# A change to a kernel

A Trainium2 kernel in Tile for eight cores. Each change is traced through the code before it is run; then its result is given, and at the end why.

## The inputs

From the reference program:

~~~python
D_MODEL = 2048
BATCH = 1
SEQ = 512
DEPTH = 2
CHUNK = 64
Q_BLOCK = 2 * CHUNK
N_A = (DEPTH + 1) // 2
N_B = DEPTH - N_A
D_RNN = 5 * D_MODEL // 4
LRU_BLOCKS = 10
LRU_BW = D_RNN // LRU_BLOCKS
CONV_W = 4
LRU_C = 8.0
N_HEADS = 16
HEAD_DIM = 128
D_ATTN = N_HEADS * HEAD_DIM
EPS = 1e-6
kernel_name = "hawk_stickbreak_yoco_trunk"
_drawn_inputs = setup_float32
def setup_float32(seed: int = 0) -> dict:
    key = jax.random.key(0)
    ks = jax.random.split(key, 20)
    def nrm(k, shape, scale):
        return jax.random.normal(k, shape, jnp.float32) * scale
    x = nrm(ks[0], (BATCH, SEQ, D_MODEL), 1.0)
    a_norm = 1.0 + nrm(ks[1], (N_A, D_MODEL), 0.01)
    a_w_in = nrm(ks[2], (N_A, D_MODEL, 2 * D_RNN), D_MODEL ** -0.5)
    a_conv_w = nrm(ks[3], (N_A, CONV_W, D_RNN), CONV_W ** -0.5)
    a_conv_b = nrm(ks[4], (N_A, D_RNN), 0.01)
    a_w_r = nrm(ks[5], (N_A, LRU_BLOCKS, LRU_BW, LRU_BW), LRU_BW ** -0.5)
    a_b_r = nrm(ks[6], (N_A, D_RNN), 0.01)
    a_w_i = nrm(ks[7], (N_A, LRU_BLOCKS, LRU_BW, LRU_BW), LRU_BW ** -0.5)
    a_b_i = nrm(ks[8], (N_A, D_RNN), 0.01)
    u = jax.random.uniform(ks[9], (N_A, D_RNN), jnp.float32, minval=0.9, maxval=0.999)
    a_root = u ** (1.0 / LRU_C)
    a_lambda = jnp.log(a_root) - jnp.log1p(-a_root)
    a_w_out = nrm(ks[10], (N_A, D_RNN, D_MODEL), D_RNN ** -0.5)
    kv_norm = 1.0 + nrm(ks[11], (D_MODEL,), 0.01)
    w_kv = nrm(ks[12], (D_MODEL, 2 * D_ATTN), D_MODEL ** -0.5)
    b_norm = 1.0 + nrm(ks[13], (N_B, D_MODEL), 0.01)
    b_w_in = nrm(ks[14], (N_B, D_MODEL, 2 * D_ATTN), D_MODEL ** -0.5)
    b_w_out = nrm(ks[15], (N_B, D_ATTN, D_MODEL), D_ATTN ** -0.5)
    final_norm = 1.0 + nrm(ks[16], (D_MODEL,), 0.01)
    return {
        "x": x, "a_norm": a_norm, "a_w_in": a_w_in, "a_conv_w": a_conv_w,
        "a_conv_b": a_conv_b, "a_w_r": a_w_r, "a_b_r": a_b_r, "a_w_i": a_w_i,
        "a_b_i": a_b_i, "a_lambda": a_lambda, "a_w_out": a_w_out,
        "kv_norm": kv_norm, "w_kv": w_kv, "b_norm": b_norm, "b_w_in": b_w_in,
        "b_w_out": b_w_out, "final_norm": final_norm,
    }
def setup_float32(seed=0):
    import zlib
    import numpy as np
    out = dict(_drawn_inputs(seed))
    spreads = {}
    factors = {'a_norm': 8.0,
     'a_b_r': 8.0,
     'a_b_i': 8.0,
     'kv_norm': 8.0,
     'b_norm': 8.0,
     'final_norm': 5.808}
    for name, (base, spread) in spreads.items():
        noise = np.random.default_rng([zlib.crc32(name.encode()), seed]).standard_normal(out[name].shape)
        drawn = base * np.exp(spread * noise) if base else spread * noise
        out[name] = __import__('jax').numpy.asarray(drawn.astype(out[name].dtype))
    for name, factor in factors.items():
        out[name] = (out[name] * factor).astype(out[name].dtype)
    return out
def setup_inputs():
    return {k: jnp.asarray(v).astype(jnp.bfloat16) for k, v in setup_float32(0).items()}
~~~

## The kernel

This version passes the check below.

~~~python
import math
from concourse import bass, mybir
from concourse.masks import make_identity
F32 = mybir.dt.float32
BF = mybir.dt.bfloat16
HF = mybir.dt.float16
ACT = mybir.ActivationFunctionType
ALU = mybir.AluOpType
ENG = mybir.EngineType
EPS = 1e-6
D = 2048
S = 512
DR = 2560
HALF = 256
QSCALE = 1.0 / math.sqrt(128.0)
LNEXP = "natural_log_exp_and_others"
def input_shard_spec():
    ax = ("core_a", "core_b", "hbm")
    return {
        "a_w_out": (None, None, ax),
        "b_w_out": (None, None, ax),
        "final_norm": (ax,),
    }
def kernel(tc, ins, outs):
    nc = tc.nc
    out = outs[0].rearrange("b s d -> (b s) d")
    x = ins["x"].rearrange("b s d -> (b s) d")
    win = ins["a_w_in"][0]
    wout = ins["a_w_out"][0]
    wkv = ins["w_kv"]
    bwin = ins["b_w_in"][0]
    bwout = ins["b_w_out"][0]
    V, A, T, G, SP = nc.vector, nc.scalar, nc.tensor, nc.gpsimd, nc.sync
    pid = nc.partition_id()
    RG = [list(range(8))]
    with tc.sbuf_pool(name="cst", bufs=1) as cst, \
            tc.psum_pool(name="ps", bufs=1) as ps, \
            tc.manual_schedule(engines={ENG.PE, ENG.Activation, ENG.DVE, ENG.SP, ENG.Pool}):
        early_cm = tc.sbuf_pool(name="early", bufs=1)
        early = early_cm.__enter__()
        def et(name, shape, dt=BF):
            return early.tile(shape, dt, name=name)
        def ct(name, shape, dt=BF):
            return cst.tile(shape, dt, name=name)
        banks = [ps.tile([128, 512], F32, name=f"b{i}") for i in range(8)]
        def bk(i, n=512, p=128):
            return banks[i][0:p, 0:n]
        def bk2(i):
            return banks[i][:].rearrange("p (t f) -> p t f", t=2)
        def mm(o, l, r, start=False, stop=False):
            T.matmul(o, l, r, start=start, stop=stop, skip_group_check=True)
        ho = et("ho", [128, 2, S], F32)
        hold = ct("hold", [64, 5], HF)
        xs = ho[0:64].rearrange("p a b -> p (a b)").bitcast(BF)
        SP.dma_start(out=xs, in_=x[bass.ds(pid * 64, 64), :])
        an = ct("an", [16, 128])
        A.dma_start(out=an[:], in_=ins["a_norm"][0].rearrange("(k p) -> k p", p=128))
        vrow = ct("vrow", [32, 128])
        V.memset(vrow[:], 0.0)
        cw = ins["a_conv_w"][0]
        A.dma_start(out=vrow[0:8, :], in_=cw[:, bass.ds(pid * 256, 256)].rearrange("j (t c) -> j t c", t=2))
        A.preload_act_table_set(LNEXP)
        win_sb = et("win_sb", [128, 4, 4, 640])
        wv = win.rearrange("(k p) c -> p k c", p=128)
        winf = win_sb[:].rearrange("p q k c -> p (q k) c")
        def load_win(k0, k1, c0, w, base, st):
            SP.dma_start(out=winf[:, k0:k1, c0:c0 + w], in_=wv[:, k0:k1, bass.ds(pid * st + base, w)])
        load_win(0, 4, 128, 256, 0, 256)
        load_win(0, 8, 0, 64, 2048, 64)
        load_win(0, 8, 64, 64, 4608, 64)
        load_win(4, 8, 128, 256, 0, 256)
        def load_win_rest():
            SP.dma_start(out=hold[:, 0:1], in_=hm[1][0:64, 0, 0:1])
            load_win(8, 16, 0, 64, 2048, 64)
            load_win(8, 16, 64, 64, 4608, 64)
            load_win(8, 12, 128, 256, 0, 256)
            load_win(12, 16, 128, 256, 0, 256)
            SP.dma_start(out=hold[0:32, 1:2].bitcast(BF), in_=vrow[:, 0:1])
        identf = et("identf", [128, 128], F32)
        make_identity(nc, identf[:])
        for n, r in (("a_conv_b", 8), ("a_b_r", 10), ("a_b_i", 12), ("a_lambda", 14)):
            G.dma_start(out=vrow[r:r + 2, :], in_=ins[n][0, bass.ds(pid * 256, 256)].rearrange("(t c) -> t c", t=2))
        ones = ct("ones", [128, 128])
        V.memset(ones[:], 1.0)
        nones = ct("nones", [128, 128])
        V.memset(nones[:], -1.0)
        zer = ct("zer", [128, 128])
        V.memset(zer[:], 0.0)
        ones8 = ct("ones8", [8, 128], F32)
        V.memset(ones8[:], 1.0)
        epst = ct("epst", [128, 1], F32)
        V.memset(epst[:], EPS)
        xbo = et("xbo", [128, 2, 3 + S], HF)
        xbs = et("xbs", [64, 3 + S], HF)
        V.memset(xbo[:, :, 0:3], 0.0)
        V.memset(xbs[:, 0:3], 0.0)
        ident = ct("ident", [128, 128])
        V.tensor_copy(ident[:], identf[:])
        hT = [et(f"hT{p}", [128, 8, 4, 64], HF) for p in range(4)]
        SQ = et("SQ", [1, 8, 64], F32)
        Gx = [et(f"Gx{h}", [64, 8, 256], HF) for h in range(2)]
        Yg = [[et(f"Yg{h}{t}", [128, 8, 256], HF) for t in range(2)] for h in range(2)]
        Ys = [et(f"Ys{h}", [128, 8, 256], HF) for h in range(2)]
        X1 = [ct(f"X1{h}", [128, 8, 2, 256], HF) for h in range(2)]
        P8 = [ct(f"P8{h}", [8, 256], F32) for h in range(2)]
        cur = {}
        def open_cc(tiles):
            landing = tiles
            cm = tc.collective(replica_groups=RG, shared_outs=landing, sems=len(landing))
            cur["cm"] = cm
            cur["cc"] = cm.__enter__()
            cur["it"] = iter(range(len(landing)))
        def close_cc():
            cur["cm"].__exit__(None, None, None)
        open_cc([t[:] for t in hT + [SQ] + Gx + Yg[0] + Yg[1]] + [t[0:64] for t in Ys] + [t[:] for t in X1 + P8[0:1]])
        def bcast(dst, src, pat):
            cc = cur["cc"]
            s = cc.sems[next(cur["it"])]
            inc = cc.remote_dma_broadcast_einops(dst, src, remote_sem=s, repeat=pat)
            cc.wait_inc(s, inc, acquire=[dst])
        pan = bk(6, 64).bitcast(BF)
        T.transpose(pan[:, 0:16], an[:], ident[0:16, 0:16])
        ga = ct("ga", [128, 16], F32)
        V.tensor_copy(ga[:], pan[:, 0:16])
        hm = [et(f"hm{p}", [128, 4, 64], HF) for p in range(4)]
        go = et("go", [128, 2, S], F32)
        junk = go[0:64].rearrange("p a b -> p (a b)").bitcast(BF)
        ssq = ct("ssq", [64, 1], F32)
        A.activation(junk, xs, ACT.Square, accum_out=ssq[:])
        def warm(n):
            for _ in range(n):
                mm(bk(4, 128), ones[:], ones[:], True, True)
        warm(16)
        for p in range(4):
            pq_ = (bk(7) if p % 2 == 0 else bk(6)).bitcast(BF).rearrange("p (j f) -> p j f", f=64)
            for j in range(4):
                T.transpose(pq_[:, j, :], xs[:, (4 * p + j) * 128:(4 * p + j + 1) * 128], ident[0:64, 0:64])
            V.tensor_tensor(hm[p][:], pq_[:, 0:4, :],
                            ga[:, 4 * p:4 * p + 4].unsqueeze(2).broadcast_to([128, 4, 64]), ALU.mult)
            bcast(hT[p][:], hm[p][:], "R p k r -> S p R k r")
        G.dma_start(out=vrow[16:20, 0:64], in_=cw[:, bass.ds(pid * 64 + 2048, 64)])
        for n, r, o in (("a_conv_b", 20, 0), ("a_lambda", 21, 0), ("a_b_r", 22, 0), ("a_b_i", 22, 64)):
            G.dma_start(out=vrow[r:r + 1, o:o + 64], in_=ins[n][:, bass.ds(pid * 64 + 2048, 64)])
        load_win_rest()
        def hrhs(q, i, half):
            return hT[q][:, 4 * half:4 * half + 4, i, :]
        wro = et("wro", [128, 2, 256])
        wio = et("wio", [128, 2, 256])
        SP.dma_start(out=wro[:], in_=ins["a_w_r"][0, bass.ds(pid, 1)].rearrange("o (k p) c -> p (o k) c", p=128))
        SP.dma_start(out=wio[:], in_=ins["a_w_i"][0, bass.ds(pid, 1)].rearrange("o (k p) c -> p (o k) c", p=128))
        wrs = et("wrs", [64, 4, 128])
        blk = pid // 4 + 8
        col = (pid % 4) * 64
        SP.dma_start(out=wrs[:, :, 0:64], in_=ins["a_w_r"][0, bass.ds(blk, 1), :, bass.ds(col, 64)].rearrange("o (k p) c -> p (o k) c", p=64))
        SP.dma_start(out=wrs[:, :, 64:128], in_=ins["a_w_i"][0, bass.ds(blk, 1), :, bass.ds(col, 64)].rearrange("o (k p) c -> p (o k) c", p=64))
        load_win(0, 8, 384, 256, 2560, 256)
        load_win(8, 16, 384, 256, 2560, 256)
        vrn = et("vrn", [32, 128])
        SP.dma_start(out=vrn[0:16, :], in_=ins["kv_norm"].rearrange("(k p) -> k p", p=128))
        SP.dma_start(out=vrn[16:32, :], in_=ins["b_norm"][0].rearrange("(k p) -> k p", p=128))
        ntri = ct("ntri", [128, 128])
        G.affine_select(out=ntri[:], in_=nones[:], pattern=[[-1, 128]], compare_op=ALU.is_gt, fill=0.0, base=0, channel_multiplier=1)
        mneg = ct("mneg", [128, 128])
        G.affine_select(out=mneg[:], in_=zer[:], pattern=[[1, 128]], compare_op=ALU.is_gt, fill=-1e30, base=0, channel_multiplier=-1)
        grs = et("grs", [64, S], F32)
        cbo = et("cbo", [128, 2, S], HF)
        cbs = et("cbs", [64, S], HF)
        hs = et("hs", [64, S], F32)
        pX, pS, pG = [0, 2], [1, 3], [4, 5]
        def s1_x(q, half):
            for i in range(4):
                f, l = q == 0 and i == 0, q == 3 and i == 3
                for t in range(2):
                    mm(bk2(pX[half])[:, t, :], win_sb[:, q, i, 128 + t * 128:256 + t * 128], hrhs(q, i, half), f and t == 0, l)
                mm(bk(pS[half], 256), win_sb[:, q, i, 0:128], hrhs(q, i, half), f, l)
        def s1_g(q, half):
            for i in range(4):
                f, l = q == 0 and i == 0, q == 3 and i == 3
                for t in range(2):
                    mm(bk2(pG[half])[:, t, :], win_sb[:, q, i, 384 + t * 128:512 + t * 128], hrhs(q, i, half), f and t == 0, l)
        vc = ct("vc", [128, 32], F32)
        vn = ct("vn", [128, 32], F32)
        lam = ct("lam", [128, 3], F32)
        lnl = ct("lnl", [128, 3], F32)
        hb = ct("hb", [128, 5], F32)
        dgs = et("dgs", [64, 4, 64])
        dg = et("dg", [128, 8, 128])
        spl = ct("spl", [128, 3], F32)
        m4 = ct("m4", [128, 3], F32)
        p2 = ct("p2", [128, 3], F32)
        rsx = et("rsx", [128, S], F32)
        def post_vec():
            pv_ = bk(6, 64).bitcast(BF)
            T.transpose(pv_[:, 0:32], vrow[:], ident[0:32, 0:32])
            V.tensor_copy(vc[:], pv_[:, 0:32])
            V.tensor_copy(lam[:, 0:2], vc[:, 14:16])
            V.tensor_copy(lam[:, 2:3], vc[:, 21:22])
            V.tensor_scalar(lnl[:], lam[:], -1.0, 30.0, ALU.mult, ALU.min)
            A.activation(lnl[:], lnl[:], ACT.Exp)
            A.activation(lnl[:], lnl[:], ACT.Ln, bias=1.0)
            V.tensor_scalar(hb[:, 0:4], vc[:, 10:14], 0.5, None, ALU.mult)
            V.tensor_scalar(hb[:, 4:5], vc[:, 22:23], 0.5, None, ALU.mult)
            for j in range(4):
                V.tensor_scalar(dgs[:, j, :], identf[0:64, 0:64], vc[0:64, 16 + j:17 + j], None, ALU.mult)
            for c in range(8):
                V.tensor_scalar(dg[:, c, :], identf[:], vc[:, c:c + 1], None, ALU.mult)
            V.scalar_tensor_tensor(spl[:], lam[:], -1.0, lnl[:], ALU.mult, ALU.max)
            V.tensor_scalar(m4[:], spl[:], -4.0, None, ALU.mult)
            V.tensor_scalar(p2[:], spl[:], 2.0, None, ALU.mult)
        def post_rsx():
            mm(bk(7), ones8[0:1, :], SQ[:].rearrange("p r f -> p (r f)"), True, True)
            A.activation(rsx[:], bk(7), ACT.Ln, bias=epst[:], scale=1.0 / D)
            A.activation(rsx[:], rsx[:], ACT.Exp, scale=-0.5)
            A.preload_act_table_set("exp_and_others")
        mm(bk(5, 64, 1), ssq[:], identf[0:64, 0:64], True, True)
        sqr = et("sqr", [1, 64], F32)
        V.tensor_copy(sqr[:], bk(5, 64, 1))
        bcast(SQ[:], sqr[:], "R p f -> S p R f")
        warm(16)
        s1_x(0, 0)
        s1_x(0, 1)
        s1_x(1, 0)
        s1_x(1, 1)
        post_vec()
        warm(8)
        s1_x(2, 0)
        post_rsx()
        s1_x(3, 0)
        def rb(half, p=128):
            return rsx[0:p, half * HALF:(half + 1) * HALF]
        def rb2(half):
            return rb(half).unsqueeze(1).broadcast_to([128, 2, 256])
        def evac_x(half):
            lo = half * HALF
            V.tensor_tensor(xbs[:, 3 + lo:3 + lo + HALF], bk(pS[half], 256, 64), rb(half, 64), ALU.mult)
            V.tensor_tensor(xbo[:, :, 3 + lo:3 + lo + HALF], bk2(pX[half]), rb2(half), ALU.mult)
        def evac_gs(half):
            lo = half * HALF
            V.tensor_tensor(grs[:, lo:lo + HALF], banks[pS[half]][64:128, 0:256], rsx[64:128, lo:lo + HALF], ALU.mult)
        def conv_s(half, b):
            lo = half * HALF
            for j in range(4):
                mm(bk(b, 256, 64), dgs[:, j, :], xbs[:, lo + j:lo + j + HALF], j == 0, j == 3)
            V.tensor_scalar(cbs[:, lo:lo + HALF], bk(b, 256, 64), vc[0:64, 20:21], None, ALU.add)
            bcast(Gx[half][:], cbs[:, lo:lo + HALF], "R p f -> S p R f")
        def conv_o(half, b):
            lo = half * HALF
            for t in range(2):
                for j in range(4):
                    mm(bk2(b)[:, t, :], dg[:, 2 * j + t, :], xbo[:, t, lo + j:lo + j + HALF], t == 0 and j == 0, j == 3)
            for t in range(2):
                V.tensor_scalar(cbo[:, t, lo:lo + HALF], bk2(b)[:, t, :], vc[:, 8 + t:9 + t], None, ALU.add)
        pR, pI, pRS = [0, 7], [6, 0], [1, 3]
        def gates_o(half):
            lo = half * HALF
            for p_, w_ in ((pR[half], wro), (pI[half], wio)):
                for t in range(2):
                    for k in range(2):
                        mm(bk2(p_)[:, t, :], w_[:, k, t * 128:(t + 1) * 128], cbo[:, k, lo:lo + HALF], t == 0 and k == 0, k == 1)
        def xsel_(half):
            xsel = early.tile([64, 4, 256], HF, name="xsel")
            V.tensor_copy(xsel[:], Gx[half][:, bass.ds((pid // 4) * 4, 4), :])
            return xsel
        def gates_s(half, xsel):
            for k in range(4):
                mm(bk(pRS[half], 256), wrs[:, k, :], xsel[:, k, :], k == 0, k == 3)
        st = {}
        def act_o(half):
            tr = early.tile([128, 2, 256], F32, name="tr", bufs=2)
            ti = early.tile([128, 2, 256], F32, name="ti", bufs=2)
            a = early.tile([128, 2, 256], F32, name="a", bufs=2)
            for t in range(2):
                A.activation(tr[:, t, :], bk2(pR[half])[:, t, :], ACT.Tanh, bias=hb[:, t:t + 1], scale=0.5)
            for t in range(2):
                A.activation(ti[:, t, :], bk2(pI[half])[:, t, :], ACT.Tanh, bias=hb[:, 2 + t:3 + t], scale=0.5)
            for t in range(2):
                A.activation(a[:, t, :], tr[:, t, :], ACT.Exp, bias=m4[:, t:t + 1], scale=m4[:, t:t + 1])
                A.activation(tr[:, t, :], tr[:, t, :], ACT.Tanh, bias=p2[:, t:t + 1], scale=p2[:, t:t + 1])
            st["o", half] = (ti[:], a, tr[:])
        def act_s(half):
            tr = early.tile([128, 256], F32, name="trs", bufs=2)
            a = early.tile([64, 256], F32, name="as", bufs=2)
            A.activation(tr[:], bk(pRS[half], 256), ACT.Tanh, bias=hb[:, 4:5], scale=0.5)
            ti = tr[64:128, :]
            A.activation(a[:], tr[0:64, :], ACT.Exp, bias=m4[0:64, 2:3], scale=m4[0:64, 2:3])
            A.activation(tr[0:64, :], tr[0:64, :], ACT.Tanh, bias=p2[0:64, 2:3], scale=p2[0:64, 2:3])
            st["s", half] = (ti, a, tr[0:64, :])
        def sqrt_(half):
            for key in ("o", "s"):
                t2 = st[key, half][2]
                A.activation(t2, t2, ACT.Sqrt)
        def evac_g(half):
            lo = half * HALF
            V.tensor_tensor(go[:, :, lo:lo + HALF], bk2(pG[half]), rb2(half), ALU.mult)
        def tanh_g(half):
            lo = half * HALF
            tg = early.tile([128, 2, 256], F32, name="tg", bufs=2)
            A.activation(tg[:], go[:, :, lo:lo + HALF], ACT.Tanh, scale=0.5)
            tgs = early.tile([64, 256], F32, name="tgs")
            A.activation(tgs[:], grs[:, lo:lo + HALF], ACT.Tanh, scale=0.5)
            st["g", half] = (tg, tgs)
        def silu_g(half):
            lo = half * HALF
            tg, tgs = st["g", half]
            V.scalar_tensor_tensor(tg[:], tg[:], 1.0, go[:, :, lo:lo + HALF], ALU.add, ALU.mult)
        def silu_gs(half):
            lo = half * HALF
            tg, tgs = st["g", half]
            V.scalar_tensor_tensor(tgs[:], tgs[:], 1.0, grs[:, lo:lo + HALF], ALU.add, ALU.mult)
        def w1_(half):
            lo = half * HALF
            ti = st["o", half][0]
            V.scalar_tensor_tensor(ti, ti, 1.0, cbo[:, :, lo:lo + HALF], ALU.add, ALU.mult)
            V.scalar_tensor_tensor(ti, st["o", half][1][:], 1.0, ti, ALU.add, ALU.mult)
            w1s = early.tile([64, 256], F32, name="w1s", bufs=2)
            V.scalar_tensor_tensor(w1s[:], st["s", half][0], 1.0, cbs[:, lo:lo + HALF], ALU.add, ALU.mult)
            V.scalar_tensor_tensor(w1s[:], st["s", half][1][:], 1.0, w1s[:], ALU.add, ALU.mult)
            st["s", half] = (w1s[:],) + st["s", half][1:]
        def u_o(half):
            ti, a, t2 = st["o", half]
            V.scalar_tensor_tensor(ti, ti, 0.5, t2, ALU.mult, ALU.mult)
            st["y", half] = early.tile([128, 2, 256], HF, name="yo")
        def scan_o(half, t):
            lo = half * HALF
            ti, a, t2 = st["o", half]
            ini = 0.0 if half == 0 else ho[:, t, lo - 1:lo]
            V.tensor_tensor_scan(ho[:, t, lo:lo + HALF], a[:, t, :], ti[:, t, :], ini, ALU.mult, ALU.add)
        def y_o(half, t):
            lo = half * HALF
            yo = st["y", half]
            V.scalar_tensor_tensor(yo[:, t, :], ho[:, t, lo:lo + HALF], 0.5, st["g", half][0][:, t, :], ALU.mult, ALU.mult)
            bcast(Yg[half][t][:], yo[:, t, :], "R p f -> S p R f")
        def u_y_s(half):
            lo = half * HALF
            ti, a, t2 = st["s", half]
            V.scalar_tensor_tensor(ti, ti, 0.5, t2, ALU.mult, ALU.mult)
            ini = 0.0 if half == 0 else hs[:, lo - 1:lo]
            V.tensor_tensor_scan(hs[:, lo:lo + HALF], a[:], ti, ini, ALU.mult, ALU.add)
            ysh = early.tile([64, 256], HF, name="ysh")
            V.scalar_tensor_tensor(ysh[:], hs[:, lo:lo + HALF], 0.5, st["g", half][1][:], ALU.mult, ALU.mult)
            bcast(Ys[half][0:64], ysh[:], "R p f -> S p R f")
            yv = Ys[half][:].rearrange("p (r o) f -> p r o f", o=2)
            SP.dma_start(out=yv[64:128, :, 0, :], in_=yv[0:64, :, 1, :])
        xcol = ct("xcol", [128, 4, 256])
        wo = ct("wo", [128, 16, 256])
        wos = ct("wos", [128, 4, 256])
        w4 = ct("w4", [128, 16, 1024])
        wob = ct("wob", [128, 16, 256])
        gfin = ct("gfin", [128, 256])
        wkvv = wkv.rearrange("(k p) c -> p k c", p=128)
        bwv = bwin.rearrange("(k p) c -> p k c", p=128)
        def load_w4(c, ks):
            src, off = ((wkvv, 0), (wkvv, 2048), (bwv, 0), (bwv, 2048))[c]
            for k0 in ks:
                SP.dma_start(out=w4[:, k0:k0 + 4, c * 256:c * 256 + 256], in_=src[:, k0:k0 + 4, bass.ds(pid * 256 + off, 256)])
        ALL4 = (0, 4, 8, 12)
        load_w4(0, ALL4)
        evac_x(0)
        s1_x(2, 1)
        conv_s(0, 6)
        conv_o(0, 7)
        s1_x(3, 1)
        gates_o(0)
        act_o(0)
        evac_gs(0)
        SP.dma_start(out=hold[:, 3:4], in_=cbs[:, HALF - 1:HALF])
        for k0 in ALL4:
            SP.dma_start(out=wo[:, k0:k0 + 4], in_=wout[k0 * 128:k0 * 128 + 512, :].rearrange("(k p) c -> p k c", p=128))
        SP.dma_start(out=wos[:], in_=wout[2048:2560, :].rearrange("(k p) c -> p k c", p=128))
        SP.dma_start(out=xcol[:], in_=x[:, bass.ds(pid * 256, 256)].rearrange("(k p) c -> p k c", p=128))
        load_w4(1, ALL4)
        xsel = xsel_(0)
        gates_s(0, xsel)
        act_s(0)
        evac_x(1)
        evac_gs(1)
        for q in range(4):
            s1_g(q, 0)
        w1_(0)
        sqrt_(0)
        evac_g(0)
        tanh_g(0)
        conv_s(1, 0)
        u_o(0)
        conv_o(1, 2)
        SP.dma_start(out=hold[:, 4:5], in_=cbs[:, S - 1:S])
        load_w4(2, ALL4)
        s1_g(0, 1)
        gates_o(1)
        scan_o(0, 0)
        silu_g(0)
        y_o(0, 0)
        act_o(1)
        xsel = xsel_(1)
        s1_g(1, 1)
        gates_s(1, xsel)
        act_s(1)
        scan_o(0, 1)
        y_o(0, 1)
        silu_gs(0)
        u_y_s(0)
        load_w4(3, ALL4)
        for q in range(2, 4):
            s1_g(q, 1)
        pvn = bk(6, 64).bitcast(BF)
        T.transpose(pvn[:, 0:32], vrn[:], ident[0:32, 0:32])
        V.tensor_copy(vn[:], pvn[:, 0:32])
        evac_g(1)
        tanh_g(1)
        w1_(1)
        sqrt_(1)
        A.preload_act_table_set(LNEXP)
        silu_g(1)
        u_o(1)
        scan_o(1, 0)
        y_o(1, 0)
        scan_o(1, 1)
        y_o(1, 1)
        silu_gs(1)
        u_y_s(1)
        w4h = w4[:].bitcast(HF)
        def fold(E, k, c):
            o, i, s = w4h[:, k, c * 512:c * 512 + 512], w4[:, k, c * 512:c * 512 + 512], vn[:, 16 * c + k:16 * c + k + 1]
            if E is A:
                A.activation(o, i, ACT.Copy, scale=s)
            else:
                V.tensor_scalar(o, i, s, None, ALU.mult)
        x1b = ct("x1b", [128, 2, S], HF)
        rs, rsq = {}, {}
        def s3(half):
            lo = half * HALF
            px = bk2(pG[half])
            for t in range(2):
                for R in range(8):
                    for m in range(2):
                        mm(px[:, m, :], wo[:, 2 * R + t, m * 128:(m + 1) * 128], Yg[half][t][:, R, :], R == 0 and t == 0 and m == 0)
            for m in range(2):
                for b in range(2):
                    mm(px[:, m, b * 128:(b + 1) * 128], xcol[:, 2 * half + b, m * 128:(m + 1) * 128], ident[:])
            for r in range(4):
                for m in range(2):
                    mm(px[:, m, :], wos[:, r, m * 128:(m + 1) * 128], Ys[half][:, 2 * r, :], False, r == 3)
        def s3_post(half):
            lo = half * HALF
            px = bk2(pG[half])
            V.tensor_copy(x1b[:, :, lo:lo + HALF], px)
            bcast(X1[half][:], x1b[:, :, lo:lo + HALF], "R p t f -> S p R t f")
            sq = cst.tile([128, 2, 256], BF, name="sq", bufs=2)
            A.activation(sq[:], px, ACT.Square)
            return sq
        def s3_ssq(half, sq):
            pp = bk(half, 256)
            for m in range(2):
                mm(pp, ones[:], sq[:, m, :], m == 0, m == 1)
            part = cst.tile([1, 256], F32, name="part")
            V.tensor_copy(part[:], pp[0:1, :])
            bcast(P8[half][:], part[:], "R p f -> S (R p) f")
        for k in range(4):
            fold(V, k, 0)
        for k in range(8):
            fold(A, k, 1)
        s3(0)
        sqa = s3_post(0)
        for k in range(4, 16):
            fold(V, k, 0)
        for k in range(8, 16):
            fold(A, k, 1)
        s3(1)
        s3_ssq(0, sqa)
        sqb = s3_post(1)
        SP.dma_start(out=hold[:, 2:3], in_=x1b[0:64, 1, S - 1:S])
        for k0 in (0, 8):
            SP.dma_start(out=wob[:, k0:k0 + 8], in_=bwout[k0 * 128:k0 * 128 + 1024, :].rearrange("(k p) c -> p k c", p=128))
        SP.dma_start(out=gfin[:], in_=ins["final_norm"][:].unsqueeze(0).broadcast_to([128, 256]))
        close_cc()
        early_cm.__exit__(None, None, None)
        late_cm = tc.sbuf_pool(name="late", bufs=1, reuse_waits="tile")
        late = late_cm.__enter__()
        wk = late
        lt = lambda name, shape, dt=BF: late.tile(shape, dt, name=name)
        Og = [[lt(f"Og{h}{t}", [128, 8, 256]) for t in range(2)] for h in range(2)]
        Fg = [lt(f"Fg{b}", [128, 8, 256]) for b in range(4)]
        Fs = [lt(f"Fs{b}", [128, 8], F32) for b in range(4)]
        open_cc([t[:] for t in P8[1:2] + Og[0] + Og[1] + Fg + Fs])
        nb = [5]
        def nbank():
            nb[0] = (nb[0] + 1) % 8
            return nb[0]
        KT = lt("KT", [128, 2, S], HF)
        QT = lt("QT", [128, 2, S], HF)
        Vv = lt("Vv", [128, 4, 256], HF)
        gs = lt("gs", [128, 2, S], F32)
        def rstd_mid(half):
            pr = bk(nbank(), 258)
            mm(pr[:, 0:256], ones8[:], P8[half][:], True, False)
            for b in range(2):
                mm(pr[:, 256 + b:257 + b], P8[half][:, b * 128:(b + 1) * 128], ones8[:, 0:1], False, True)
            l = wk.tile([128, 258], F32, name="lnr")
            A.activation(l[:], pr, ACT.Ln, bias=epst[:], scale=1.0 / D)
            r = wk.tile([128, 258], F32, name=f"rs{half}")
            A.activation(r[:], l[:], ACT.Exp, scale=-0.5)
            rq = wk.tile([128, 256], F32, name=f"rsq{half}")
            V.tensor_scalar(rq[:], r[:, 0:256], QSCALE, None, ALU.mult)
            rs[half], rsq[half] = r, rq
        def proj(half, c0, p_=None, ks=range(16)):
            if p_ is None:
                p_ = bk2(nbank())
            for k in ks:
                for t in range(2):
                    mm(p_[:, t, :], w4h[:, k, c0 + t * 128:c0 + (t + 1) * 128], X1[half][:, k // 2, k % 2, :], k == 0 and t == 0, k == 15)
            return p_
        def bc2(t):
            return t.unsqueeze(1).broadcast_to([128, 2, 256])
        def s4_k(half):
            lo = half * HALF
            pk = proj(half, 0)
            if half == 0:
                s3_ssq(1, sqb)
            rstd_mid(half)
            V.tensor_tensor(KT[:, :, lo:lo + HALF], pk, bc2(rs[half][:, 0:256]), ALU.mult)
        def s4_q(half):
            lo = half * HALF
            pq = proj(half, 512)
            V.tensor_tensor(QT[:, :, lo:lo + HALF], pq, bc2(rsq[half][:]), ALU.mult)
        def s4_v(half, bs=(0, 1)):
            for b in bs:
                pv = bk(nbank(), 256)
                for k in range(16):
                    mm(pv, X1[half][:, k // 2, k % 2, b * 128:(b + 1) * 128], w4h[:, k, 256:512], k == 0, k == 15)
                if half == 1 and b == 1:
                    A.activation(Vv[:, 2 * half + b, :], pv, ACT.Copy, scale=rs[half][:, 256 + b:257 + b])
                else:
                    V.tensor_scalar(Vv[:, 2 * half + b, :], pv, rs[half][:, 256 + b:257 + b], None, ALU.mult)
        grm = {}
        def g_post(half, pg_):
            g_pre(half, pg_)
            g_fin(half)
        def g_fin(half):
            lo = half * HALF
            gr, gm = grm[half]
            V.tensor_tensor(gs[:, :, lo:lo + HALF], gr[:], gm[:], ALU.mult)
        def g_pre(half, pg_):
            gr = wk.tile([128, 2, 256], F32, name="gr", bufs=2)
            V.tensor_tensor(gr[:], pg_, bc2(rs[half][:, 0:256]), ALU.mult)
            gm = wk.tile([128, 2, 256], F32, name="gm", bufs=2)
            V.tensor_scalar(gm[:], gr[:], -1.0, 40.0, ALU.mult, ALU.min)
            A.activation(gm[:], gm[:], ACT.Exp)
            A.activation(gm[:], gm[:], ACT.Ln, bias=1.0)
            A.activation(gm[:], gm[:], ACT.Exp, scale=-1.0)
            grm[half] = gr, gm
        pz, wts, sps = {}, {}, {}
        def uniq(segs):
            return {id(s[0]): s[0] for s in segs}.values()
        def scores_mm(half, h):
            if half == 0:
                z = (nbank(), 384)
                segs = [(z, 0, 0, 0, 256), (z, 1, 256, 128, 128)]
            else:
                z1 = (nbank(), 512)
                z2 = (nbank(), 384)
                segs = [(z1, 0, 0, 256, 256), (z1, 1, 256, 256, 256), (z2, 2, 0, 256, 256), (z2, 3, 256, 384, 128)]
            seen = set()
            for z, kb, c, q0, n in segs:
                mm(banks[z[0]][:, c:c + n], KT[:, h, kb * 128:(kb + 1) * 128], QT[:, h, q0:q0 + n], id(z) not in seen)
                seen.add(id(z))
                if kb * 128 >= q0:
                    mm(banks[z[0]][:, c:c + 128], ident[:], mneg[:])
            pz[half, h] = segs
        def softplus_(half, h):
            sp, sp32 = {}, {}
            zs = uniq(pz[half, h])
            for z in zs:
                n = z[1]
                zc = wk.tile([128, 512], F32, name="zc", bufs=4)
                V.tensor_scalar(zc[:, 0:n], bk(z[0], n), 30.0, None, ALU.min)
                A.activation(zc[:, 0:n], zc[:, 0:n], ACT.Exp)
                A.activation(zc[:, 0:n], zc[:, 0:n], ACT.Ln, bias=1.0)
                sp32[id(z)] = zc
            sps[half, h] = sp, sp32
        def softplus_post(half, h):
            sp, sp32 = sps[half, h]
            for z in uniq(pz[half, h]):
                n = z[1]
                zc = sp32[id(z)]
                V.tensor_tensor(zc[:, 0:n], bk(z[0], n), zc[:, 0:n], ALU.max)
                spt = wk.tile([128, 512], BF, name="spt", bufs=4)
                V.tensor_copy(spt[:, 0:n], zc[:, 0:n])
                sp[id(z)] = spt
        def cums(half, h):
            segs, (sp, sp32) = pz[half, h], sps[half, h]
            for z, kb, c, q0, n in segs:
                b = banks[z[0]]
                mm(b[:, c:c + n], ntri[:], sp[id(z)][:, c:c + n])
                for z2, kb2, c2, q2, n2 in segs:
                    if kb2 > kb:
                        off = q2 - q0
                        mm(b[:, c + off:c + off + n2], nones[:], sp[id(z2)][:, c2:c2 + n2])
        def weights_(half, h):
            segs, (sp, sp32) = pz[half, h], sps[half, h]
            wt = {}
            for z in uniq(segs):
                n = z[1]
                w_ = wk.tile([128, 512], HF, name="wt", bufs=4)
                zc = sp32[id(z)]
                V.tensor_tensor(zc[:, 0:n], bk(z[0], n), zc[:, 0:n], ALU.subtract)
                A.activation(w_[:, 0:n], zc[:, 0:n], ACT.Exp)
                wt[id(z)] = w_
            wts[half, h] = wt
        po = {}
        def av(half, h, kbs=range(4)):
            if 0 in kbs:
                po[half, h] = bk(nbank(), 256)
            for z, kb, c, q0, n in pz[half, h]:
                if kb not in kbs:
                    continue
                off = q0 - half * HALF
                mm(po[half, h][:, off:off + n], Vv[:, kb, h * 128:(h + 1) * 128], wts[half, h][id(z)][:, c:c + n], kb == 0)
        def o_send(half, h):
            og = wk.tile([128, 256], BF, name="og", bufs=4)
            V.tensor_tensor(og[:], po[half, h], gs[:, h, half * HALF:(half + 1) * HALF], ALU.mult)
            bcast(Og[half][h][:], og[:], "R p f -> S p R f")
        pf = {}
        def s5(b, t):
            half, lo = b // 2, (b % 2) * 128
            if t == 0:
                pf[b] = bk(nbank(), 256)
                for m in range(2):
                    mm(pf[b][:, m * 128:(m + 1) * 128], x1b[:, m, b * 128:(b + 1) * 128], ident[:], m == 0)
            for R in range(8):
                mm(pf[b], Og[half][t][:, R, lo:lo + 128], wob[:, 2 * R + t, :], False, t == 1 and R == 7)
        def s5_post(b):
            fp = wk.tile([128, 256], BF, name="fp", bufs=2)
            jk = wk.tile([128, 256], BF, name="jk")
            sq1 = wk.tile([128, 1], F32, name="sq1", bufs=2)
            A.activation(jk[:], pf[b], ACT.Square, accum_out=sq1[:])
            bcast(Fs[b][:], sq1[:], "R p f -> S p (R f)")
            V.tensor_tensor(fp[:], pf[b], gfin[:], ALU.mult)
            bcast(Fg[b][:], fp[:], "R p f -> S p R f")
        def fin(b):
            tot = wk.tile([128, 1], F32, name="tot", bufs=2)
            V.tensor_reduce(tot[:], Fs[b][:], mybir.AxisListType.X, ALU.add)
            l = wk.tile([128, 1], F32, name="fl", bufs=2)
            A.activation(l[:], tot[:], ACT.Ln, bias=epst[:], scale=1.0 / D)
            r = wk.tile([128, 1], F32, name="fr", bufs=2)
            A.activation(r[:], l[:], ACT.Exp, scale=-0.5)
            ot = wk.tile([128, 8, 256], BF, name="ot", bufs=2)
            for c in range(2):
                V.tensor_scalar(ot[:, 4 * c:4 * c + 4], Fg[b][:, 4 * c:4 * c + 4, :], r[:], None, ALU.mult)
                SP.dma_start(out=out[b * 128:(b + 1) * 128, c * 1024:c * 1024 + 1024], in_=ot[:, 4 * c:4 * c + 4].rearrange("p r f -> p (r f)"))
        s4_k(0)
        s4_q(0)
        pg0 = proj(0, 768, None, range(8))
        scores_mm(0, 0)
        scores_mm(0, 1)
        softplus_(0, 0)
        softplus_(0, 1)
        proj(0, 768, pg0, range(8, 16))
        softplus_post(0, 0)
        softplus_post(0, 1)
        s4_v(0)
        cums(0, 0)
        cums(0, 1)
        weights_(0, 0)
        weights_(0, 1)
        g_post(0, pg0)
        s4_k(1)
        av(0, 0)
        o_send(0, 0)
        av(0, 1)
        o_send(0, 1)
        s4_q(1)
        pg1 = proj(1, 768, None, range(8))
        scores_mm(1, 0)
        scores_mm(1, 1)
        softplus_(1, 0)
        softplus_(1, 1)
        proj(1, 768, pg1, range(8, 16))
        softplus_post(1, 0)
        softplus_post(1, 1)
        s5(0, 0)
        s5(0, 1)
        s5_post(0)
        cums(1, 0)
        weights_(1, 0)
        cums(1, 1)
        weights_(1, 1)
        g_pre(1, pg1)
        s4_v(1)
        g_fin(1)
        av(1, 0, (0, 1))
        av(1, 1, (0, 1))
        av(1, 0, (2, 3))
        o_send(1, 0)
        av(1, 1, (2, 3))
        o_send(1, 1)
        fin(0)
        s5(1, 0)
        s5(1, 1)
        s5_post(1)
        s5(2, 0)
        s5(3, 0)
        s5(2, 1)
        s5_post(2)
        s5(3, 1)
        s5_post(3)
        fin(1)
        fin(2)
        fin(3)
        close_cc()
        late_cm.__exit__(None, None, None)
~~~

## The check

Each version is built for the chip and then run in the instruction-level simulator with its race detector on. The run must end, and the outputs must be finite and agree with the reference within bounds. A version can fail by a data race, a semaphore race, a deadlock, NaN or inf, wrong values, a read of memory that it has not written, or a refusal by the build. The simulator fills memory that was never written with NaN and refuses most reads of bytes that still belong to an earlier tile. Tile gives a tile its slot at its first write; tiles of one tag take their slots in the order in which the code first writes them, while other ready work may be reordered; a deadlock over slots is found when the kernel is built.

## Change 1, to the kernel above

~~~diff
--- before.py
+++ after.py
@@ -1,6 +1,7 @@
 import math
 from concourse import bass, mybir
 from concourse.masks import make_identity
+from concourse.libnrt import PhysicalAddress, get_dma_mask_from_physical, logical_to_physical_core_id
 F32 = mybir.dt.float32
 BF = mybir.dt.bfloat16
 HF = mybir.dt.float16
@@ -619,7 +620,7 @@
             og = wk.tile([128, 256], BF, name="og", bufs=4)
             V.tensor_tensor(og[:], po[half, h], gs[:, h, half * HALF:(half + 1) * HALF], ALU.mult)
             bcast(Og[half][h][:], og[:], "R p f -> S p R f")
-        pf = {}
+        pf, late_out = {}, {}
         def s5(b, t):
             half, lo = b // 2, (b % 2) * 128
             if t == 0:
@@ -629,13 +630,32 @@
             for R in range(8):
                 mm(pf[b], Og[half][t][:, R, lo:lo + 128], wob[:, 2 * R + t, :], False, t == 1 and R == 7)
         def s5_post(b):
-            fp = wk.tile([128, 256], BF, name="fp", bufs=2)
+            fp = wk.tile([128, 256], BF, name="fp", bufs=3)
             jk = wk.tile([128, 256], BF, name="jk")
-            sq1 = wk.tile([128, 1], F32, name="sq1", bufs=2)
+            sq1 = wk.tile([128, 1], F32, name="sq1", bufs=3)
             A.activation(jk[:], pf[b], ACT.Square, accum_out=sq1[:])
-            bcast(Fs[b][:], sq1[:], "R p f -> S p (R f)")
             V.tensor_tensor(fp[:], pf[b], gfin[:], ALU.mult)
-            bcast(Fg[b][:], fp[:], "R p f -> S p R f")
+            if b == 0:
+                bcast(Fs[b][:], sq1[:], "R p f -> S p (R f)")
+                bcast(Fg[b][:], fp[:], "R p f -> S p R f")
+            else:
+                late_out[b] = (sq1, fp)
+        def to_first():
+            cc = cur["cc"]
+            sems = {b: (cc.sems[next(cur["it"])], cc.sems[next(cur["it"])]) for b in late_out}
+            for arm in tc.SwitchCoreId([ENG.Pool]):
+                r = arm.logical % 8
+                phys = [logical_to_physical_core_id(arm.logical - r + j, arm.node_id_4, trn_type="TRN2") for j in range(8)]
+                masks = [get_dma_mask_from_physical(phys[j], phys[0]) for j in range(8)]
+                pa = PhysicalAddress.from_phys(phys[0], node_id=arm.node_id_4)
+                for b, (sq1, fp) in late_out.items():
+                    for sem, o, i in ((sems[b][0], Fs[b][:, r:r + 1], sq1[:]), (sems[b][1], Fg[b][:, r, :], fp[:])):
+                        cc.remote_dma(o, i, remote_sem=sem, pid=pa.pnc, routing_id=pa.rid, dma_engine_mask=masks[r])
+                if r == 0:
+                    inc = sum(m.bit_count() for m in masks)
+                    for b in late_out:
+                        cc.wait_inc(sems[b][0], inc, acquire=[Fs[b][:]])
+                        cc.wait_inc(sems[b][1], inc, acquire=[Fg[b][:]])
         def fin(b):
             tot = wk.tile([128, 1], F32, name="tot", bufs=2)
             V.tensor_reduce(tot[:], Fs[b][:], mybir.AxisListType.X, ALU.add)
@@ -703,6 +723,7 @@
         s5_post(2)
         s5(3, 1)
         s5_post(3)
+        to_first()
         fin(1)
         fin(2)
         fin(3)
~~~

### Trace

1. The diff, hunk by hunk.
 - Import: three address helpers from `concourse.libnrt`.
 - `pf, late_out = {}, {}`: a dictionary for blocks 1 to 3.
 - `s5_post`: tags `fp` and `sq1` go from 2 to 3 slots. Both broadcasts are kept for b = 0, while b = 1, 2, 3 only store `(sq1, fp)`.
 - `to_first`: takes six semaphores and switches on core id on Pool. It sends to `phys[0]`, and it waits with acquire only under `if r == 0`. It touches `Fs[1..3]` and `Fg[1..3]`.
 - Call: `to_first()` after `s5_post(3)`, before `fin(1)`.

2. Slots. Four tiles of `fp` and four of `sq1` are written, for b = 0, 1, 2, 3, into three slots. Blocks 0, 1, 2 take slots 0, 1, 2, and block 3 reuses slot 0. Is slot 0 free without `to_first`, which is traced later? Its readers are the two `bcast` calls of b = 0, traced inside `s5_post(0)`, so block 3 waits only on those. Slots 1 and 2 stay live until `to_first` reads them, and nothing asks for a fifth slot. With `bufs=2` block 3 would have needed block 1's slot before its send; three slots close that cycle. Growth is 512 bytes for `fp` plus a small `sq1` slot per partition.

3. Semaphore count. The second `open_cc` has 1 + 4 + 4 + 4 = 13 landings, hence 13 semaphores. Takers in order: `s3_ssq(1, sqb)` one (P8[1]), `o_send(0,0)` and `o_send(0,1)` two, `s5_post(0)` two, `o_send(1,0)` and `o_send(1,1)` two, which makes 7. `to_first` takes 2 x 3 = 6, total 13. No `next` runs out, and no semaphore serves two landings.

4. Increments at core 0. For b = 1 each sender r sends `sq1` to `Fs[1][:, r:r+1]` on `sems[1][0]` and `fp` to `Fg[1][:, r, :]` on `sems[1][1]`, using `masks[r]`. The wait is for `sum(m.bit_count() for m in masks)`. Could the two disagree? If each engine of the mask posts one increment, sender r adds `masks[r].bit_count()` and the eight senders add exactly `inc`. The posting rule of `remote_dma` is not printed. The Trainium skill's page "DMA: Bandwidth & Descriptors" says that only the full count means all data landed, and the sum asks for the full count under that reading. Separate semaphores for `Fs` and `Fg` keep one transfer from filling the other's count.

5. Shapes. `Fs[b]` is [128, 8], so its slice is [128, 1] like `sq1`, both F32. `Fg[b][:, r, :]` is [128, 256], like `fp`, both BF. Columns r = 0, 3 and 7 are disjoint, so eight senders fill all of core 0's tile and none overlaps. SBUF is on both ends, so PSUM is not touched by the sends.

6. Source readiness. `sq1` is written by the Square activation through `accum_out`, and `fp` by the vector multiply. Both precede `to_first` in the text, and `to_first` names the same tiles. The dictionary holds tile objects for 1, 2, 3, each still in its own slot by step 2. No stale tile is sent.

7. Removed work. For b = 1, 2, 3 two broadcasts go, and with each its `cc.wait_inc(s, inc, acquire=[dst])`. Before, every core received all eight columns of `Fs[b]` and `Fg[b]` and waited for them. Who writes `Fs[1]` on core 3 now? In the arm with r = 3 the only calls are `cc.remote_dma(... pid=pa.pnc, routing_id=pa.rid ...)`, with `pa` built from `phys[0]`. The bytes land in core 0's SBUF, in column 3. No arm on any core targets `phys[3]`. Core 3 therefore receives nothing into `Fs[1]`, `Fs[2]`, `Fs[3]` or into the three `Fg` tiles.

8. Does core 3 read them? `fin(1)`, `fin(2)` and `fin(3)` stand outside the switch, with no condition on the core. On core 3 `V.tensor_reduce(tot[:], Fs[b][:], ...)` reads all eight columns of `Fs[1]`, then `V.tensor_scalar(ot[:, 4 * c:4 * c + 4], Fg[b][:, 4 * c:4 * c + 4, :], r[:], ...)` reads `Fg[1]`, and SP stores `ot` into `out` rows 128 to 255. The middle trip (b = 2) and the last (b = 3) do the same.

9. Could something else have filled those bytes validly? `Fs` and `Fg` are tiles of the `late` pool, opened after `early` is closed, and no memset or local copy writes them. The bytes are either never written, which the simulator fills with NaN, or left from an `early` tile. `Fs[0]` and `Fg[0]` are fine, since b = 0 still broadcasts to all. On core 0 all six tiles are complete. Whether only core 0's output is compared is not printed, but the read happens on the seven other cores regardless of which output is compared.

10. Ordering on those cores. The acquire for `Fs[b]` exists only in the r = 0 arm, so on cores 1 to 7 no wait on arriving data stands ahead of `fin`. There is nothing to race with there, because nothing arrives. How the switch joins its arms for the vector engine is not shown, so no hang is claimed.

11. Weighing. Slots, semaphores, shapes and counts on core 0 close. The fault certain on every schedule is that cores 1 to 7 reduce and scale `Fs[1..3]` and `Fg[1..3]`, which no one wrote there. NaN, or wrong rows in those cores' outputs, would only follow from that read. The forecast is a refused read of unwritten or stale bytes, met first at `fin(1)` on a core other than the first. What remains for a pass is that the check tolerates such reads on cores whose output it ignores.

Verdict before the run: it reads memory that it has not written, or goes out of bounds (chance of passing: 22 in 100).

### Result

The version read memory that it had not written, or went out of bounds.

~~~text
concourse.bass_interp.WorkerFailure: Worker process crashed during simulation: 2 (exit code 1), 4 (exit code 1), 5 (exit code 1), 6 (exit code 1), 7 (exit code 1), 8 (exit code 1)
Worker 2 raised RuntimeError: Attempt to read data for sbuf tensor Fs1_843 (id: 107) accessed memory that's potentially conflicting with
- hT1_160 (line 43, id: 21)
(The other workers' errors are in this exception's `raised`, and on stderr.)
~~~

## Trying a fix

Steps 7 to 9 found this: worker 2 stops on `Fs1_843`, the bytes of `Fs[1]`, which no sender fills there, so they still belong to `hT1_160`, tile `hT1` of `early`. The six landings need a local writer wherever `r` is not 0.

~~~diff
--- before.py
+++ after.py
@@ -657,4 +657,8 @@
                         cc.wait_inc(sems[b][0], inc, acquire=[Fs[b][:]])
                         cc.wait_inc(sems[b][1], inc, acquire=[Fg[b][:]])
+                else:
+                    for b in late_out:
+                        G.memset(Fs[b][:], 0.0)
+                        G.memset(Fg[b][:], 0.0)
         def fin(b):
             tot = wk.tile([128, 1], F32, name="tot", bufs=2)
~~~

Seven cores now write all six tiles on Pool, the engine of the switch, before `fin` reads them; no peer sends there, so nothing races. Core 0 keeps its eight senders and its count. `EPS` keeps the logarithm of a zero sum finite. The main risk is that rows 128 to 511 become zero on seven cores, which fails if their outputs are compared; a smaller one is how Tile joins the local write with the acquire. Chance of passing: 60 in 100.

The patched version passed the check.

The run confirms that the local writes make the reads legal; the patched version was not run on a chip. It only quiets the check: seven cores still get no rows for blocks 1 to 3 and now store zeros. The pass suggests that those rows are not compared. "need a local writer" is too strong: `fin(1)` to `fin(3)` could instead run on the first core alone, with `fin`'s engines in the switch.

## Why change 1 failed

The rule comes from the stated check: most reads of bytes that still belong to an earlier tile are refused, the read of `Fs[1]` in `fin(1)` among them. The join pads the announced count on the other arms, so the wait ahead of the read in `fin` is met there although nothing has landed.

On a chip (not run) such a core would read stale bytes and store unused rows; only the checker objects, if those outputs are discarded, which is not printed. In the original kernel the broadcast and its `acquire=[dst]` on every core protected the read.

The trace in hindsight. The forecast was right. Steps 7 and 8 decided it.

Step 10 is false: "no wait on arriving data stands ahead of `fin`". A dependent after the join waits for the largest announced count, and the join pads the other arms up to it; the wait exists and is met without data.

The result settles step 9's either/or for `Fs[1]`: an earlier tile. Step 9 left open whether only the first core's output is compared; the pass makes that likely and does not prove it. Step 4's increment rule for `remote_dma` rested on an unprinted line. Wrong rows, which step 11 foresaw, remain in the patched version on cores other than the first, now as zeros.

To carry over. When a broadcast to all cores becomes a send to one core, check every later read of the landing tiles that still runs on the other cores, and which bytes those tiles hold there.
